# A change to a kernel

A Trainium2 kernel in Tile for eight cores. Each change is traced through the code before it is run; then its result is given, and at the end why.

## The inputs

From the reference program:

~~~python
D_MODEL = 1024
BATCH = 1
SEQ = 256
DEPTH = 2
D_PLE = 256
D_POOL = 512
D_CONV = D_MODEL - D_POOL
POOL_WINDOWS = (2, 4, 8, 16)
N_POOL_GROUPS = len(POOL_WINDOWS)
POOL_GROUP_DIM = D_POOL // N_POOL_GROUPS
CONV_WIDTH = 31
D_IN_PROJ = D_POOL + 2 * D_CONV
D_FF_DENSE = 2816
N_EXPERTS = 8
TOP_K = 2
D_FF_EXPERT = 3584
N_DENSE = (DEPTH + 1) // 2
N_MOE = DEPTH // 2
DEEPNORM_ALPHA = (2.0 * DEPTH) ** 0.25
DEEPNORM_BETA = (8.0 * DEPTH) ** -0.25
LN_EPS = 1e-5
kernel_name = "hybrid_pool_conformer_moe_deepnorm"
_drawn_inputs = setup_float32
def setup_float32(seed: int = 0) -> dict:
    key = jax.random.key(0)
    ks = iter(jax.random.split(key, 32))
    f32 = jnp.float32
    def nrm(shape, scale):
        return jax.random.normal(next(ks), shape, f32) * scale
    def gain(shape):
        return 1.0 + nrm(shape, 0.02)
    L = DEPTH
    return {
        "x": nrm((BATCH, SEQ, D_MODEL), 1.0),
        "p": nrm((DEPTH, BATCH, SEQ, D_PLE), 1.0),
        "w_in": nrm((L, D_MODEL, D_IN_PROJ), D_MODEL ** -0.5),
        "pool_w": nrm((L, N_POOL_GROUPS, POOL_GROUP_DIM, POOL_GROUP_DIM), POOL_GROUP_DIM ** -0.5),
        "pool_scale": gain((L, D_POOL)),
        "conv_w": nrm((L, CONV_WIDTH, D_CONV), CONV_WIDTH ** -0.5),
        "conv_b": nrm((L, D_CONV), 0.02),
        "conv_ln_g": gain((L, D_CONV)),
        "conv_ln_b": nrm((L, D_CONV), 0.02),
        "conv_pw": nrm((L, D_CONV, D_CONV), D_CONV ** -0.5),
        "w_out": nrm((L, D_MODEL, D_MODEL), DEEPNORM_BETA * D_MODEL ** -0.5),
        "ln1_g": gain((L, D_MODEL)),
        "ln1_b": nrm((L, D_MODEL), 0.02),
        "dense_w1": nrm((N_DENSE, D_MODEL, D_FF_DENSE), D_MODEL ** -0.5),
        "dense_w3": nrm((N_DENSE, D_MODEL, D_FF_DENSE), D_MODEL ** -0.5),
        "dense_w2": nrm((N_DENSE, D_FF_DENSE, D_MODEL), DEEPNORM_BETA * D_FF_DENSE ** -0.5),
        "router_w": nrm((N_MOE, D_MODEL, N_EXPERTS), D_MODEL ** -0.5),
        "exp_w1": nrm((N_MOE, N_EXPERTS, D_MODEL, D_FF_EXPERT), D_MODEL ** -0.5),
        "exp_w3": nrm((N_MOE, N_EXPERTS, D_MODEL, D_FF_EXPERT), D_MODEL ** -0.5),
        "exp_w2": nrm((N_MOE, N_EXPERTS, D_FF_EXPERT, D_MODEL), DEEPNORM_BETA * D_FF_EXPERT ** -0.5),
        "ln2_g": gain((L, D_MODEL)),
        "ln2_b": nrm((L, D_MODEL), 0.02),
        "ple_gate_w": nrm((L, D_MODEL, D_MODEL), D_MODEL ** -0.5),
        "ple_w": nrm((L, D_PLE, D_MODEL), DEEPNORM_BETA * D_PLE ** -0.5),
    }
def setup_float32(seed=0):
    import zlib
    import numpy as np
    out = dict(_drawn_inputs(seed))
    spreads = {}
    factors = {'pool_scale': 7.327, 'conv_b': 5.899, 'conv_ln_g': 7.109, 'conv_ln_b': 8.0}
    for name, (base, spread) in spreads.items():
        noise = np.random.default_rng([zlib.crc32(name.encode()), seed]).standard_normal(out[name].shape)
        drawn = base * np.exp(spread * noise) if base else spread * noise
        out[name] = __import__('jax').numpy.asarray(drawn.astype(out[name].dtype))
    for name, factor in factors.items():
        out[name] = (out[name] * factor).astype(out[name].dtype)
    return out
def setup_inputs():
    return {k: jnp.asarray(v).astype(jnp.bfloat16) for k, v in setup_float32(0).items()}
~~~

## The kernel

This version passes the check below.

~~~python
import numpy as np
import ml_dtypes
from concourse import mybir
import concourse.bass as bass
ACT = mybir.ActivationFunctionType
OP = mybir.AluOpType
BF = mybir.dt.bfloat16
F32 = mybir.dt.float32
F32R = mybir.dt.float32r
AX = mybir.AxisListType
ALPHA = 4.0 ** 0.25
EPS = 1e-5
G = [list(range(8))]
def input_shard_spec():
    c = ("core_a", "core_b", "hbm")
    return {
        "pool_w": (None, ("core_a", "core_b"), None, "hbm"),
        "pool_scale": (None, c),
        "conv_w": (None, None, c),
        "conv_b": (None, c),
        "dense_w1": (None, None, c),
        "dense_w3": (None, None, c),
        "dense_w2": (None, c, None),
        "exp_w1": (None, c, None, None),
        "exp_w3": (None, c, None, None),
        "exp_w2": (None, c, None, None),
    }
def _consts():
    bf = ml_dtypes.bfloat16
    ident = np.eye(128, dtype=np.float32)
    band = np.zeros((4, 128, 2, 256), np.float32)
    for g, w in enumerate((2, 4, 8, 16)):
        m = np.zeros((256, 256), np.float32)
        for t in range(256):
            lo = max(0, t - w + 1)
            m[lo : t + 1, t] = 1.0 / min(t + 1, w)
            m[t, t] -= 1.0
        band[g] = m.reshape(2, 128, 256).transpose(1, 0, 2)
    tri = np.triu(np.ones((128, 128), np.float32), 1)
    iota = np.broadcast_to(np.arange(256, dtype=np.float32) - 256.0, (128, 256))
    iota8 = np.broadcast_to(np.arange(8, dtype=np.float32), (128, 8))
    misc = np.concatenate([ident, tri, iota, iota8], axis=1).astype(bf)
    return misc, band.astype(bf)
def kernel(tc, ins, outs):
    nc = tc.nc
    misc_np, band_np = _consts()
    misc_d = nc.inline_tensor(misc_np, name="c_misc")
    band_d = nc.inline_tensor(band_np, name="c_band")
    pid = nc.sync.partition_id()
    pidv = nc.vector.partition_id()
    chain = []
    gates = []
    DEPTH = 4
    SY = mybir.DependencyInfo(mybir.DependencyClass.Sync, mybir.DependencyReason.DATA)
    def load(out, in_):
        d = nc.sync.dma_start(out=out, in_=in_)
        chain.append(d)
        return d
    def wload(out, in_):
        d = nc.sync.dma_start(out=out, in_=in_)
        if len(chain) >= DEPTH:
            tc.add_manual_dep(d.ins, chain[-DEPTH].ins.name, SY, reason="pace")
        while gates:
            tc.add_manual_dep(d.ins, gates.pop().ins.name, SY, reason="gate")
        chain.append(d)
        return d
    from contextlib import ExitStack
    with ExitStack() as es:
        cp = es.enter_context(tc.sbuf_pool(name="const", bufs=1))
        wp = es.enter_context(tc.sbuf_pool(name="wts", bufs=1))
        ap = es.enter_context(tc.sbuf_pool(name="act", bufs=1))
        a2 = es.enter_context(tc.sbuf_pool(name="act2", bufs=2))
        xp = es.enter_context(tc.sbuf_pool(name="xch", bufs=4))
        ep = es.enter_context(tc.sbuf_pool(name="exp", bufs=8))
        pp = es.enter_context(tc.psum_pool(name="ps", bufs=4))
        acc_p = es.enter_context(tc.psum_pool(name="psacc", bufs=1))
        es.enter_context(
            tc.manual_schedule(engines={mybir.EngineType.PE, mybir.EngineType.Activation, mybir.EngineType.DVE, mybir.EngineType.SP})
        )
        nc.scalar.preload_act_table(ACT.Silu)
        x_nat = xp.tile([128, 2, 1024], BF, name="x_nat", tag="X")
        xv = ins["x"][0].rearrange("(b p) c -> p b c", p=128)
        misc = cp.tile([128, 520], BF, name="misc")
        nc.scalar.dma_start(out=misc[:], in_=misc_d[:, :])
        for b in range(2):
            load(x_nat[:, b, :], xv[:, b, :])
        ident = misc[:, 0:128]
        tri = misc[:, 128:256]
        iota = misc[:, 256:512]
        iota8 = misc[:, 512:520]
        win, winp = [None] * 2, [None] * 2
        def load_vg(i, f):
            w = wp.tile([128, 8, 128], BF, name="win_vg", tag="win_vg")
            src = ins["w_in"][i].rearrange("(k p) c -> p k c", p=128)
            f(w[:, :, 0:64], src[:, :, bass.ds(pid * 64 + 512, 64)])
            f(w[:, :, 64:128], src[:, :, bass.ds(pid * 64 + 1024, 64)])
            win[i] = w
        def load_wpl(i, f):
            src = ins["w_in"][i].rearrange("(k p) c -> p k c", p=128)
            wpl = wp.tile([128, 8, 128], BF, name="win_p", tag="win_p")
            f(wpl[:], src[:, :, bass.ds((pid // 2) * 128, 128)])
            winp[i] = wpl
        load_vg(0, load)
        load_wpl(0, load)
        cw = cp.tile([31, 2, 64], BF, name="cw")
        nc.scalar.dma_start(out=cw[:], in_=ins["conv_w"].rearrange("i k c -> k i c"))
        band = cp.tile([128, 2, 256], BF, name="band")
        load(band[:], band_d[bass.ds(pid // 2, 1), :, :, :].rearrange("o p b t -> p (o b) t"))
        GBO = cp.tile([2, 2, 128], BF, name="GBO")
        for q, n in enumerate(("ln2_g", "ln2_b")):
            nc.sync.dma_start(out=GBO[q : q + 1], in_=ins[n][:, bass.ds(pid * 128, 128)].unsqueeze(0))
        vecB = cp.tile([36, 128], BF, name="vecB")
        nc.gpsimd.memset(vecB[:], 0.0)
        nc.gpsimd.dma_start(out=vecB[32:34, 0:64], in_=ins["conv_b"][:, :])
        nc.gpsimd.dma_start(out=vecB[34:36, 0:64], in_=ins["pool_scale"][:, :])
        for j, n in enumerate(("conv_ln_g", "conv_ln_b")):
            nc.gpsimd.dma_start(out=vecB[16 * j : 16 * j + 16, 64:128], in_=ins[n].rearrange("i (r c) -> (i r) c", c=64))
        vecA = cp.tile([64, 128], BF, name="vecA")
        for j, n in enumerate(("ln1_g", "ln1_b", "ln2_g", "ln2_b")):
            nc.gpsimd.dma_start(out=vecA[16 * j : 16 * j + 16, :], in_=ins[n].rearrange("i (k c) -> (i k) c", c=128))
        p_nat = cp.tile([128, 2, 2, 256], BF, name="p_nat")
        nc.gpsimd.dma_start(out=p_nat[:], in_=ins["p"][:, 0].rearrange("i (b t) c -> t i b c", t=128))
        rw8 = cp.tile([8, 128, 8], BF, name="rw8")
        nc.gpsimd.dma_start(out=rw8[:], in_=ins["router_w"][0].rearrange("(k p) e -> k p e", p=128))
        plw, WM, WC = [None] * 2, [None] * 2, [None] * 2
        def load_mix(i, rest=True):
            t = a2.tile([128, 64], BF, name="plw", tag="plw")
            wload(t[:], ins["pool_w"][i, 0])
            plw[i] = t
            t = wp.tile([128, 8, 1024], BF, name="WM", tag="WM")
            srcw = ins["w_out"][i, 0:512].rearrange("(r p) c -> p r c", p=64)
            for h in range(2):
                wload(t[0:64, 4 * h : 4 * h + 4], srcw[:, 4 * h : 4 * h + 4])
            WM[i] = t
            if rest:
                load_cpw(i)
            WC[i] = wp.tile([128, 4, 1024], BF, name="WC", tag="WC")
        def load_cpw(i):
            wload(WM[i][64:128, :, 0:512], ins["conv_pw"][i].rearrange("(r p) c -> p r c", p=64))
        def load_wc(i, h):
            srcw = ins["w_out"][i, 512:1024].rearrange("(k p) c -> p k c", p=128)
            wload(WC[i][:, 2 * h : 2 * h + 2], srcw[:, 2 * h : 2 * h + 2])
        load_mix(0)
        DN = wp.tile([128, 8704], BF, name="DN", tag="DN")
        dw1 = DN[:, 0:2816].rearrange("p (k c) -> p k c", k=8)
        dw3 = DN[:, 2816:5632].rearrange("p (k c) -> p k c", k=8)
        dw2 = DN[:, 5632:8704].rearrange("p (k c) -> p k c", k=3)
        def load_dense():
            wload(dw1, ins["dense_w1"][0].rearrange("(k p) c -> p k c", p=128))
            wload(dw3, ins["dense_w3"][0].rearrange("(k p) c -> p k c", p=128))
        def load_dw2a():
            wload(dw2[:, 0:2, :], ins["dense_w2"][0, 0:256].rearrange("(k p) c -> p k c", p=128))
        def load_dw2b():
            wload(dw2[0:96, 2, :], ins["dense_w2"][0, 256:352])
        ple_w = [None] * 2
        def load_ple(i):
            g = wp.tile([128, 8, 128], BF, name="gw", tag="gw")
            w = wp.tile([128, 2, 128], BF, name="pw", tag="pw")
            wload(g[:], ins["ple_gate_w"][i].rearrange("(k p) c -> p k c", p=128)[:, :, bass.ds(pid * 128, 128)])
            wload(w[:], ins["ple_w"][i].rearrange("(k p) c -> p k c", p=128)[:, :, bass.ds(pid * 128, 128)])
            ple_w[i] = g, w
        ew = []
        pieces = [(c, j) for c in range(14) for j in range(3)]
        def load_pieces(n):
            for _ in range(n):
                c, j = pieces.pop(0)
                if j == 0:
                    ew.append((
                        ep.tile([128, 8, 256], BF, name="ew1", tag="ew1"),
                        ep.tile([128, 8, 256], BF, name="ew3", tag="ew3"),
                        ep.tile([128, 2, 1024], BF, name="ew2", tag="ew2"),
                    ))
                t = ew[c][j]
                if j < 2:
                    src = ins[("exp_w1", "exp_w3")[j]][0, 0, :, c * 256 : (c + 1) * 256].rearrange("(k p) f -> p k f", p=128)
                else:
                    src = ins["exp_w2"][0, 0, c * 256 : (c + 1) * 256, :].rearrange("(k p) f -> p k f", p=128)
                wload(t[:], src)
        onesb = cp.tile([128, 128], BF, name="onesb")
        nc.vector.memset(onesb[:], 1.0)
        ones512 = cp.tile([128, 128], BF, name="ones512")
        nc.vector.memset(ones512[:], 1.0 / 512)
        ones1024 = cp.tile([128, 128], BF, name="ones1024")
        nc.vector.memset(ones1024[:], 1.0 / 1024)
        po = [[acc_p.tile([128, 512], F32, name=f"po{jb}{q}") for q in range(2)] for jb in range(2)]
        def warm(n):
            for _ in range(n):
                nc.tensor.matmul(
                    po[0][0][:].rearrange("p (a f) -> p a f", a=4), onesb[:], onesb[:].unsqueeze(1).to_broadcast([128, 4, 128]),
                    start=True, stop=True,
                )
        warm(6)
        sls = []
        for q in range(3):
            t = cp.tile([128, 256], F32, name=f"esl{q}")
            nc.gpsimd.memset(t[:], 0.0)
            sls.append(t)
        I2 = cp.tile([128, 64], BF, name="I2")
        nc.vector.tensor_add(I2[:], ident[:, 0:64], ident[:, 64:128])
        wT = cp.tile([128, 2, 16], BF, name="wT")
        nc.vector.memset(wT[:], 0.0)
        D = []
        def build_D(i, eng):
            d = cp.tile([128, 16, 64], BF, name=f"D{i}")
            eng.tensor_tensor(
                d[:],
                I2[:].unsqueeze(1).to_broadcast([128, 16, 64]),
                wT[:, i, :].unsqueeze(2).to_broadcast([128, 16, 64]),
                OP.mult,
            )
            D.append(d)
        X = xp.tile([128, 8, 256], BF, name="X0", tag="X")
        for q in range(4):
            pt = pp.tile([128, 2, 256], BF, name="pt", tag="mm")
            for b in range(2):
                for k2 in range(2):
                    k = q * 2 + k2
                    nc.tensor.transpose(pt[:, k2, b * 128 : (b + 1) * 128], x_nat[:, b, k * 128 : (k + 1) * 128], ident)
            if q % 2 == 0:
                nc.vector.tensor_copy(X[:, 2 * q : 2 * q + 2, :], pt[:])
            else:
                nc.scalar.copy(X[:, 2 * q : 2 * q + 2, :], pt[:])
        pt = pp.tile([64, 2, 32], BF, name="ptc", tag="mm")
        for i in range(2):
            nc.tensor.transpose(pt[:, i, 0:31], cw[:, i, :], ident[0:31, 0:31])
        nc.scalar.mul(wT[0:64, :, :], pt[:].rearrange("p i (k o) -> p i k o", o=2)[:, :, :, 0], 0.5)
        nc.scalar.mul(wT[64:128, :, 0:15], pt[:, :, 0:30].rearrange("p i (k o) -> p i k o", o=2)[:, :, :, 1], 0.5)
        build_D(0, nc.vector)
        VA = cp.tile([128, 64], F32, name="VA")
        VB = cp.tile([128, 36], F32, name="VB")
        VAb = cp.tile([128, 64], BF, name="VAb")
        m01 = cp.tile([128, 2], F32, name="m01")
        pT = []
        rwf = cp.tile([128, 8, 8], F32, name="rwf")
        def params_b():
            pt = pp.tile([128, 36], BF, name="ptv", tag="mm")
            nc.tensor.transpose(pt[:], vecB[:], ident[0:36, 0:36])
            nc.vector.tensor_copy(VB[:], pt[:])
        def params_a():
            pt = pp.tile([128, 64], BF, name="ptv", tag="mm")
            nc.tensor.transpose(pt[:], vecA[:], ident[0:64, 0:64])
            nc.vector.tensor_copy(VA[:], pt[:])
            nc.vector.tensor_copy(VAb[:], pt[:])
            nc.vector.tensor_copy(m01[:], ident[:, 0:2])
            own_tokens(X, xf0)
            load_wc(0, 0)
            load_wc(0, 1)
            load_dense()
        def params():
            for i in range(2):
                pt = pp.tile([128, 2, 256], BF, name="ptp", tag="mm")
                for k in range(2):
                    for b in range(2):
                        nc.tensor.transpose(pt[:, k, b * 128 : (b + 1) * 128], p_nat[:, i, b, k * 128 : (k + 1) * 128], ident)
                t = cp.tile([128, 2, 256], BF, name=f"pT{i}")
                nc.scalar.mul(t[:], pt[:], 0.5)
                pT.append(t)
            pt = pp.tile([128, 8, 8], BF, name="ptr", tag="mm")
            for e in range(8):
                nc.tensor.transpose(pt[:, e, :], rw8[:, :, e], ident[0:8, 0:8])
            nc.vector.tensor_copy(rwf[:].rearrange("p k e -> p e k"), pt[:])
            build_D(1, nc.gpsimd)
            for q in range(2):
                nc.vector.memset(po[1][q][:], 0.0)
        def coll(out, in_, **kw):
            with tc.collective(replica_groups=G, shared_outs=[out], sems=1) as cc:
                (recv,) = cc.sems
                inc = cc.remote_dma_broadcast_einops(out, in_, remote_sem=recv, **kw)
                cc.wait_inc(recv, inc, acquire=[out])
        def coll_tok(out, in_):
            with tc.collective(replica_groups=G, shared_outs=[out], sems=1) as cc:
                (recv,) = cc.sems
                inc = 0
                for b in range(2):
                    inc += cc.remote_dma_broadcast_einops(
                        out[:, b], in_[16 * b : 16 * b + 16], remote_sem=recv, repeat="R j f -> S (R j) f"
                    )
                cc.wait_inc(recv, inc, acquire=[out])
        def own_tokens(X, dst):
            v = X[:].rearrange("p k (b r j) -> p k b r j", b=2, r=8)
            dv = dst[:].rearrange("p k (b j) -> p k b j", b=2)
            for b in range(2):
                nc.vector.tensor_copy(dv[:, :, b, :], v[:, :, b, bass.ds(pidv, 1), :].rearrange("p k o j -> p k (o j)"))
        def ln_tail(sl, z, T, g, b, outs_):
            n_ = sl.stop - sl.start
            bt = lambda a: a.unsqueeze(1).to_broadcast([n_, 8, 32])
            bc = lambda a: a.unsqueeze(2).to_broadcast([n_, 8, 32])
            mm = ap.tile([128, 32], F32, name="mm", tag="mm")[sl]
            nc.vector.tensor_copy(mm, T[:, 0, :])
            ve = ap.tile([128, 32], F32, name="ve", tag="ve")[sl]
            nc.vector.tensor_mul(ve, mm, mm)
            nc.vector.scalar_tensor_tensor(ve, T[:, 1, :], EPS, ve, OP.add, OP.subtract)
            nc.vector.tensor_scalar(ve, ve, EPS, None, OP.max)
            sd = ap.tile([128, 32], F32, name="sd", tag="sd")[sl]
            nc.scalar.activation(sd, ve, ACT.Sqrt)
            nc.scalar.preload_act_table(ACT.Silu)
            nz = ap.tile([128, 8, 32], F32, name="nz", tag="nz")[sl]
            nc.vector.tensor_sub(nz, z, bt(mm))
            nc.vector.tensor_mul(nz, nz, bc(g))
            rs = ap.tile([128, 32], F32, name="rs", tag="rs")[sl]
            nc.vector.reciprocal(rs, sd)
            nc.vector.tensor_mul(nz, nz, bt(rs))
            return [nc.vector.tensor_add(o, nz, bc(b)) for o in outs_][0]
        bt = lambda a: a.unsqueeze(1).to_broadcast([128, 8, 32])
        bc = lambda a: a.unsqueeze(2).to_broadcast([128, 8, 32])
        def resid_z(xf, pm, jn, i):
            c0 = jn * 32 + i * 8
            z = ap.tile([128, 8, 32], F32, name="z", tag="z")
            nc.vector.scalar_tensor_tensor(z[:], xf, ALPHA, pm, OP.mult, OP.add)
            sq = ap.tile([128, 8, 32], BF, name="sq", tag="sq")
            nc.scalar.activation(sq[:], z[:], ACT.Square)
            zg = a2.tile([128, 8, 32], BF, name="zgb", tag="xb")
            zi = nc.vector.tensor_mul(zg[:], z[:], bc(VA[:, c0 : c0 + 8]))
            zb = ap.tile([128, 8, 32], BF, name="zb", tag="zb")
            nc.vector.tensor_copy(zb[:], z[:])
            T = pp.tile([128, 2, 32], F32, name="T", tag="mm")
            for r in range(8):
                nc.tensor.matmul(T[:, 1, :], ones1024[:], sq[:, r, :], start=(r == 0), stop=False, skip_group_check=True)
            for r in range(8):
                nc.tensor.matmul(T[:, 0, :], ones1024[:], zb[:, r, :], start=False, stop=(r == 7), skip_group_check=True)
            ST = a2.tile([128, 48], F32, name="ST", tag="ST")
            nm = ap.tile([128, 32], F32, name="nm", tag="mm")
            nc.vector.tensor_scalar(nm[:], T[:, 0, :], -1.0, None, OP.mult)
            ve = ap.tile([128, 32], F32, name="ve", tag="ve")
            nc.vector.tensor_mul(ve[:], nm[:], nm[:])
            nc.vector.scalar_tensor_tensor(ve[:], T[:, 1, :], EPS, ve[:], OP.add, OP.subtract)
            nc.vector.tensor_scalar(ve[:], ve[:], EPS, None, OP.max)
            sd = ap.tile([128, 32], F32, name="sd", tag="sd")
            nc.scalar.activation(sd[:], ve[:], ACT.Sqrt)
            nc.scalar.preload_act_table(ACT.Silu)
            cb0 = ap.tile([128, 32], F32, name="cb0", tag="cb0")
            nc.vector.tensor_scalar(cb0[:], nm[:], m01[:, 0:1], None, OP.mult)
            nc.vector.reciprocal(ST[:, 0:32], sd[:])
            si = nc.vector.scalar_tensor_tensor(ST[:, 32:48].bitcast(BF), sd[:], m01[:, 1:2], cb0[:], OP.mult, OP.add)
            return z, zg, ST, nm, zi, si
        def coll2(o1, i1, o2, i2):
            with tc.collective(replica_groups=G, shared_outs=[o1, o2], sems=2) as cc:
                s1, s2 = cc.sems
                n1 = cc.remote_dma_broadcast_einops(o1, i1, remote_sem=s1, repeat="R p f -> S p R f")
                n2 = cc.remote_dma_broadcast_einops(o2, i2, remote_sem=s2, repeat="R p f -> S p R f")
                cc.wait_inc(s1, n1, acquire=[o1])
                cc.wait_inc(s2, n2, acquire=[o2])
        def send_z(zg, ST, name):
            Z = xp.tile([128, 8, 8, 32], BF, name=name, tag="X")
            S = ap.tile([128, 8, 48], F32, name="STr", tag="STr")
            coll2(Z[:].rearrange("p r k t -> p r (k t)"), zg[:].rearrange("p k t -> p (k t)"), S[:], ST[:])
            return Z, S
        def gb_rows(dst, w, c0, n):
            pr_ = pp.tile([2, n], F32, name="gbr", tag="mm")
            for k in range(8):
                nc.tensor.matmul(pr_[:], VAb[:, c0 + k : c0 + k + 17 : 16], w[:, k, :], start=(k == 0), stop=(k == 7))
            nc.vector.tensor_copy(dst, pr_[:])
        def mixer(i, xk, n4, xo, post, post2):
            pvg = pp.tile([128, 256], F32, name="pvg", tag="mm")
            for k in range(8):
                nc.tensor.matmul(n4(pvg[:]), win[i][:, k, :], xk(k), start=(k == 0), stop=(k == 7))
            sg = ap.tile([64, 256], F32, name="sg", tag="sg")
            nc.scalar.activation(sg[:], pvg[64:128, :], ACT.Tanh, scale=0.5)
            V2 = ap.tile([128, 288], BF, name="V2", tag="V2")
            nc.gpsimd.memset(V2[:, 0:30], 0.0)
            nc.gpsimd.memset(V2[64:128, 284:288], 0.0)
            nc.gpsimd.memset(V2[0:64, 284:288], 0.0)
            nc.vector.scalar_tensor_tensor(V2[0:64, 30:286], sg[:], 1.0, pvg[0:64, :], OP.add, OP.mult)
            nc.vector.tensor_copy(V2[64:128, 29:285], V2[0:64, 30:286])
            pu = pp.tile([128, 256], F32, name="pu", tag="mm")
            for k in range(8):
                nc.tensor.matmul(n4(pu[:]), winp[i][:, k, :], xk(k), start=(k == 0), stop=(k == 7))
            u = ap.tile([128, 256], BF, name="u", tag="u")
            nc.scalar.copy(u[:], pu[:])
            py = pp.tile([64, 256], F32, name="py", tag="mm")
            for k in range(8):
                nc.tensor.matmul(py[:], D[i][:, k, :], V2[:, 2 * k : 2 * k + 256], start=(k == 0), stop=False)
            post()
            pd = pp.tile([128, 2, 64], F32, name="pd", tag="mm")
            for b in range(2):
                nc.tensor.matmul(pd[:, b, :], u[:, b * 128 : (b + 1) * 128], plw[i][:], start=(b == 0), stop=(b == 1), skip_group_check=True)
            for k in range(8, 16):
                nc.tensor.matmul(py[:], D[i][:, k, :], V2[:, 2 * k : 2 * k + 256], start=False, stop=(k == 15))
            d = ap.tile([128, 2, 64], BF, name="d", tag="d")
            nc.vector.tensor_copy(d[:], pd[:])
            ym = ap.tile([128, 8, 32], BF, name="ym", tag="ym")
            perm = lambda a: a.rearrange("p s (b j) -> p b s j", b=2)
            nat = lambda a: a.rearrange("p (b s j) -> p b s j", b=2, s=8)
            nc.scalar.activation(perm(ym[64:128]), nat(py[:]), ACT.Identity, bias=VB[0:64, 32 + i : 33 + i])
            nc.scalar.preload_act_table(ACT.Sqrt)
            ppo = pp.tile([64, 256], F32, name="ppo", tag="mm")
            for b in range(2):
                nc.tensor.matmul(ppo[:], d[:, b, :], band[:, b, :], start=(b == 0), stop=(b == 1))
            gates.append(nc.vector.tensor_scalar(perm(ym[0:64]), nat(ppo[:]), VB[0:64, 34 + i : 35 + i], None, OP.mult))
            YA = a2.tile([128, 8, 32], BF, name="YA", tag="YA")
            coll(YA[:], ym[:], rearrange="R p S t -> S p R t")
            post2()
            warm(4)
            yc = YA[64:128]
            sq = ap.tile([128, 8, 32], BF, name="sqc", tag="sq")
            nc.scalar.activation(sq[64:128], yc, ACT.Square)
            T = pp.tile([128, 2, 32], F32, name="Tc", tag="mm")
            for r in range(8):
                nc.tensor.matmul(T[:, 0, :], ones512[64:128], YA[64:128, r, :], start=(r == 0), stop=False, skip_group_check=True)
            for r in range(8):
                nc.tensor.matmul(T[:, 1, :], ones512[64:128], sq[64:128, r, :], start=False, stop=(r == 7), skip_group_check=True)
            pm = pp.tile([128, 8, 32], F32, name="pm", tag="mm")
            for m in range(8):
                for r in range(8):
                    nc.tensor.matmul(
                        pm[:, m, :], WM[i][0:64, r, m * 128 : (m + 1) * 128], YA[0:64, r, :],
                        start=(m == 0 and r == 0), stop=False, skip_group_check=True,
                    )
            warm(3)
            sn = ap.tile([128, 8, 32], F32, name="sn", tag="sn")
            ln_tail(slice(64, 128), yc, T[64:128], VB[64:128, i * 8 : i * 8 + 8], VB[64:128, 16 + i * 8 : 24 + i * 8], [sn[64:128]])
            s = ap.tile([128, 8, 32], BF, name="s", tag="s")
            nc.scalar.activation(s[64:128], sn[64:128], ACT.Silu)
            nc.scalar.preload_act_table(ACT.Sqrt)
            pc = pp.tile([128, 4, 32], F32, name="pc", tag="mm")
            for m in range(4):
                for r in range(8):
                    nc.tensor.matmul(
                        pc[:, m, :], WM[i][64:128, r, m * 128 : (m + 1) * 128], s[64:128, r, :],
                        start=(m == 0 and r == 0), stop=(m == 3 and r == 7), skip_group_check=True,
                    )
            yv = ap.tile([128, 4, 32], BF, name="yv", tag="yv")
            nc.vector.tensor_copy(yv[:], pc[:])
            for m in range(8):
                for k in range(4):
                    nc.tensor.matmul(
                        pm[:, m, :], WC[i][:, k, m * 128 : (m + 1) * 128], yv[:, k, :],
                        start=False, stop=(m == 7 and k == 3), skip_group_check=True,
                    )
            return pm
        def resid_ln(xf, pm, jn, i, f32_first=False, gate=False, f32=True):
            zb = ap.tile([128, 8, 32], BF, name="zb", tag="zb")
            nc.vector.scalar_tensor_tensor(zb[:], xf, ALPHA, pm, OP.mult, OP.add)
            sq = ap.tile([128, 8, 32], BF, name="sq", tag="sq")
            nc.scalar.activation(sq[:], zb[:], ACT.Square)
            z = ap.tile([128, 8, 32], F32, name="z", tag="z")
            nc.vector.scalar_tensor_tensor(z[:], xf, ALPHA, pm, OP.mult, OP.add)
            T = pp.tile([128, 2, 32], F32, name="T", tag="mm")
            for r in range(8):
                nc.tensor.matmul(T[:, 0, :], ones1024[:], zb[:, r, :], start=(r == 0), stop=False, skip_group_check=True)
            for r in range(8):
                nc.tensor.matmul(T[:, 1, :], ones1024[:], sq[:, r, :], start=False, stop=(r == 7), skip_group_check=True)
            warm(5)
            xo = ap.tile([128, 8, 32], F32, name="xn", tag="xn")
            c0 = jn * 32 + i * 8
            xb = a2.tile([128, 8, 32], BF, name="xb", tag="xb")
            o = [xo[:]] if f32_first else [xb[:], xo[:]] if f32 else [xb[:]]
            first = ln_tail(slice(0, 128), z[:], T[:], VA[:, c0 : c0 + 8], VA[:, c0 + 16 : c0 + 24], o)
            if gate:
                gates.append(first)
            if f32_first:
                nc.scalar.copy(xb[:], xo[:])
            return xo, xb
        def reduce_scatter(pf_bf, mid):
            rc = xp.tile([128, 8, 256], BF, name="rc", tag="X")
            nc.scalar.preload_act_table(ACT.Sqrt)
            coll(rc[:], pf_bf[:], rearrange="R p S t -> S p R t")
            mid()
            warm(4)
            ps = pp.tile([128, 256], F32, name="rs_ps", tag="mm")
            for r in range(8):
                nc.tensor.matmul(ps[:], ident, rc[:, r, :], start=(r == 0), stop=(r == 7))
            return ps[:].rearrange("p (m t) -> p m t", m=8)
        xf0 = ap.tile([128, 8, 32], F32, name="xo", tag="xo")
        pm = mixer(0, lambda k: X[:, k, :], lambda a: a, xf0, params_b, params_a)
        z1, zg1, ST1, nm1, zi, si = resid_z(xf0[:], pm[:], 0, 0)
        gates.append(zi)
        load_dw2a()
        gates.append(si)
        load_dw2b()
        load_ple(0)
        load_vg(1, wload)
        load_wpl(1, wload)
        load_mix(1, rest=False)
        X1, S1 = send_z(zg1, ST1, "X1")
        x1 = ap.tile([128, 8, 32], F32, name="xn", tag="xn")
        nc.vector.tensor_add(x1[:], z1[:], bt(nm1[:]))
        nc.vector.tensor_mul(x1[:], x1[:], bc(VA[:, 0:8]))
        nc.vector.tensor_mul(x1[:], x1[:], bt(ST1[:, 0:32]))
        nc.vector.tensor_add(x1[:], x1[:], bc(VA[:, 16:24]))
        wr = cp.tile([2, 2, 352], BF, name="wr")
        gb_rows(wr[:, 0, :], dw1, 0, 352)
        gb_rows(wr[:, 1, :], dw3, 0, 352)
        warm(3)
        h = ap.tile([128, 3, 256], BF, name="h", tag="hd")
        r8 = lambda a: a.rearrange("p (r t) -> p r t", r=8)
        h13s = []
        for m in range(3):
            mm = 128 if m < 2 else 96
            h13 = pp.tile([128, 2, 256], F32, name="h13", tag="mm")
            for j, w in enumerate((dw1, dw3)):
                for k in range(8):
                    nc.tensor.matmul(
                        r8(h13[0:mm, j, :]), w[:, k, m * 128 : m * 128 + mm], X1[:, :, k, :],
                        start=(j == 0 and k == 0), stop=False, skip_group_check=True,
                    )
            h13s.append(h13)
        for m in range(3):
            mm = 128 if m < 2 else 96
            for j in range(2):
                nc.tensor.matmul(
                    r8(h13s[m][0:mm, j, :]), wr[:, j, m * 128 : m * 128 + mm], S1[0:2, :, 32:48].bitcast(BF),
                    start=False, stop=True, skip_group_check=True,
                )
            rsx = S1[0:mm, :, 0:32]
            a1 = ap.tile([128, 256], F32, name="a1", tag=("P", "Pg")[m % 2])
            nc.vector.tensor_mul(r8(a1[0:mm]), r8(h13s[m][0:mm, 0, :]), rsx)
            sl = a2.tile([128, 256], F32, name="sl", tag="sl")
            nc.scalar.activation(sl[0:mm], a1[0:mm], ACT.Silu)
            a3 = ap.tile([128, 256], F32, name="a3", tag=("Sm", "t2")[m % 2])
            nc.vector.tensor_mul(r8(a3[0:mm]), r8(h13s[m][0:mm, 1, :]), rsx)
            (nc.vector if m == 2 else nc.gpsimd).tensor_mul(h[0:mm, m, :], sl[0:mm], a3[0:mm])
        params()
        def evac_pf(pf, pa, c2):
            o = pf[:].rearrange("p s (m t) -> p m s t", m=8)[:, 2 * c2 : 2 * c2 + 2]
            src = pa[:].rearrange("p j (s t) -> p j s t", s=8)
            if c2 % 2 == 0:
                return nc.vector.tensor_copy(o, src)
            return nc.scalar.copy(o, src)
        pf = xp.tile([128, 8, 256], BF, name="pf", tag="X")
        for c2 in range(4):
            pa = pp.tile([128, 2, 256], F32, name="pa", tag="mm")
            for j in range(2):
                c = c2 * 2 + j
                for m in range(3):
                    mm = 128 if m < 2 else 96
                    nc.tensor.matmul(pa[:, j, :], dw2[0:mm, m, c * 128 : (c + 1) * 128], h[0:mm, m, :], start=(m == 0), stop=(m == 2))
            last = evac_pf(pf, pa, c2)
        gates.append(last)
        load_cpw(1)
        OD = wp.tile([128, 8704], BF, name="OD", tag="DN")
        O = [OD[:, 0:1024], OD[:, 1024:2048]]
        nc.gpsimd.memset(O[1], 0.0)
        NB = 8
        pqs = []
        wg2 = cp.tile([2, 2, 128], BF, name="wg2")
        def ple_pre(i):
            pq = pp.tile([128, 256], F32, name="pq", tag="mm")
            for k in range(2):
                nc.tensor.matmul(pq[:], ple_w[i][1][:, k, :], pT[i][:, k, :], start=(k == 0), stop=(k == 1))
            t = ap.tile([128, 256], F32, name="pqs", tag="pqs")
            nc.vector.tensor_copy(t[:], pq[:])
            pqs.append(t)
            gb_rows(wg2[:, i, :], ple_w[i][0], 32 + i * 8, 128)
        def ple(i, zg, ST):
            Y2, S2 = send_z(zg, ST, "Y2")
            warm(4)
            Y2v = Y2[:].rearrange("p r k (b j) -> p k b r j", b=2)
            S2v = S2[:, :, 0:32].rearrange("p r (b j) -> p b r j", b=2)
            S2c = S2[0:2, :, 32:48].bitcast(BF).rearrange("p r (b j) -> p b r j", b=2)
            pg = pp.tile([128, 2, 256], F32, name="pg", tag="mm")
            for k in range(8):
                nc.tensor.matmul(n4(pg[:, 0, :]), ple_w[i][0][:, k, :], Y2v[:, k], start=(k == 0), stop=False, skip_group_check=True)
            warm(4)
            nc.tensor.matmul(n4(pg[:, 0, :]), wg2[:, i, :], S2c, start=False, stop=False, skip_group_check=True)
            nc.tensor.matmul(n4(pg[:, 1, :]), GBO[:, i, :], S2c, start=False, stop=True, skip_group_check=True)
            zo = ap.tile([128, 256], F32, name="zo", tag="sn")
            for b in range(2):
                nc.vector.tensor_copy(
                    n4(zo[:])[:, b], Y2v[:, bass.ds(pidv, 1), b].rearrange("p o r j -> p (o r) j")
                )
            ga_ = ap.tile([128, 256], F32, name="ga_", tag="tg1")
            nc.vector.tensor_mul(n4(ga_[:]), n4(pg[:, 0, :]), S2v)
            tg = ap.tile([128, 256], F32, name="tg", tag="nz")
            nc.scalar.activation(tg[:], ga_[:], ACT.Tanh, scale=0.5)
            nc.vector.tensor_add(zo[:], pg[:, 1, :], zo[:])
            nc.vector.tensor_mul(n4(zo[:]), n4(zo[:]), S2v)
            t2 = ap.tile([128, 256], F32, name="t2", tag="t2")
            nc.vector.scalar_tensor_tensor(t2[:], tg[:], 1.0, pqs[i][:], OP.add, OP.mult)
            y3b = ap.tile([128, 256], BF, name="y3b", tag="x3b")
            gates.append(nc.vector.tensor_add(y3b[:], zo[:], t2[:]))
            return y3b
        n4 = lambda a: a.rearrange("p (b r j) -> p b r j", b=2, r=8)
        ps = reduce_scatter(pf, lambda: ple_pre(0))
        _, zg2, ST2, _, zi, si = resid_z(x1[:], ps, 1, 0)
        gates.append(zi)
        load_wc(1, 0)
        gates.append(si)
        load_wc(1, 1)
        load_pieces(1)
        x3b = ple(0, zg2, ST2)
        X3 = xp.tile([128, 8, 256], BF, name="X3", tag="X")
        coll(X3[:], x3b[:], repeat="R p f -> S p R f")
        load_pieces(3)
        warm(5)
        x3 = ap.tile([128, 8, 32], F32, name="x3", tag="xo")
        def fill1():
            own_tokens(X3, x3)
            load_pieces(8)
            load_ple(1)
        pm = mixer(1, lambda k: X3[:, k, :], lambda a: a, x3, lambda: None, fill1)
        y1, y1b = resid_ln(x3[:], pm[:], 0, 1, f32_first=True)
        pl = pp.tile([32, 8], F32, name="pl", tag="mm")
        for k in range(8):
            nc.tensor.matmul(pl[:], y1[:, k, :], rwf[:, k, :], start=(k == 0), stop=(k == 7))
        yt = ap.tile([32, 8, 128], BF, name="yt", tag="yt")
        ptys = []
        for hh_ in range(2):
            pty = pp.tile([32, 4, 128], BF, name="pty", tag="mm")
            for k in range(4):
                nc.tensor.transpose(pty[:, k, :], y1b[:, 4 * hh_ + k, :], ident)
            ptys.append(pty)
        nc.scalar.copy(yt[:, 0:4], ptys[0][:])
        L = ap.tile([32, 8], F32, name="L", tag="L")
        nc.vector.tensor_copy(L[:], pl[:])
        m8 = ap.tile([32, 8], F32, name="m8", tag="m8")
        i8 = ap.tile([32, 8], mybir.dt.uint32, name="i8", tag="i8")
        nc.vector.max(m8[:], L[:])
        dm = ap.tile([32, 1], F32, name="dm", tag="dm")
        nc.vector.tensor_sub(dm[:], m8[:, 0:1], m8[:, 1:2])
        nc.vector.max_index(i8[:], m8[:], L[:])
        i8f = ap.tile([32, 8], F32, name="i8f", tag="i8f")
        nc.vector.tensor_copy(i8f[:], i8[:])
        th = ap.tile([32, 1], F32, name="th", tag="th")
        nc.scalar.activation(th[:], dm[:], ACT.Tanh, scale=0.5)
        nc.scalar.copy(yt[:, 4:8], ptys[1][:])
        w12 = ap.tile([32, 2], F32, name="w12", tag="w12")
        nc.vector.tensor_scalar(w12[:, 0:1], th[:], 0.5, 0.5, OP.mult, OP.add)
        nc.vector.tensor_scalar(w12[:, 1:2], th[:], -0.5, 0.5, OP.mult, OP.add)
        ga = ap.tile([32, 8], F32, name="ga", tag="ga")
        gb = ap.tile([32, 8], F32, name="gb", tag="gb")
        nc.vector.tensor_scalar(ga[:], iota8[0:32], i8f[:, 0:1], w12[:, 0:1], OP.is_equal, OP.mult)
        nc.vector.tensor_scalar(gb[:], iota8[0:32], i8f[:, 1:2], w12[:, 1:2], OP.is_equal, OP.mult)
        gates.append(nc.vector.tensor_add(ga[:], ga[:], gb[:]))
        load_pieces(12)
        GA = ap.tile([128, 2, 8], F32, name="GA", tag="GA")
        XT = xp.tile([128, 2, 1024], BF, name="XT", tag="X")
        ytf = yt[:].rearrange("p k c -> p (k c)")
        with tc.collective(replica_groups=G, shared_outs=[XT[:], GA[:]], sems=2) as cc:
            sx, sg = cc.sems
            ix = ig = 0
            for b in range(2):
                ix += cc.remote_dma_broadcast_einops(XT[:, b], ytf[16 * b : 16 * b + 16], remote_sem=sx, repeat="R j f -> S (R j) f")
            for b in range(2):
                ig += cc.remote_dma_broadcast_einops(GA[:, b], ga[16 * b : 16 * b + 16], remote_sem=sg, repeat="R j f -> S (R j) f")
            cc.wait_inc(sg, ig, acquire=[GA[:]])
            cc.wait_inc(sx, ix, acquire=[XT[:]])
        warm(4)
        hps = []
        for q in range(3):
            t = pp.tile([128, 2, 256], F32, name="eh13", tag="mm")
            nc.scalar.activation(t[:, 1, :], iota, ACT.Copy, scale=0.0)
            hps.append(t)
        gap_ = GA[:, :, bass.ds(pidv, 1)].rearrange("p b o -> p (b o)")
        mkb = ap.tile([128, 2], BF, name="mkb", tag="mkb")
        nc.vector.tensor_scalar(mkb[:], gap_, 0.0, None, OP.is_gt)
        gate = ap.tile([128, 2], F32, name="gate", tag="gate")
        nc.vector.tensor_copy(gate[:], gap_)
        pr = pp.tile([128, 4], F32, name="pr", tag="mm")
        nc.tensor.matmul(pr[:, 2:3], onesb[:], mkb[:, 0:1], start=True, stop=False, skip_group_check=True)
        nc.tensor.matmul(pr[:, 2:3], onesb[:], mkb[:, 1:2], start=False, stop=False, skip_group_check=True)
        nc.tensor.matmul(pr[:, 0:1], tri, mkb[:, 0:1], start=False, stop=False, skip_group_check=True)
        nc.tensor.matmul(pr[:, 1:2], onesb[:], mkb[:, 0:1], start=False, stop=False, skip_group_check=True)
        nc.tensor.matmul(pr[:, 1:2], tri, mkb[:, 1:2], start=False, stop=True, skip_group_check=True)
        cnt = ap.tile([1, 2], mybir.dt.int32, name="cnt", tag="cnt")
        nc.vector.tensor_scalar(cnt[:, 0:1], pr[0:1, 2:3], 1.0, None, OP.max)
        nc.vector.tensor_scalar(cnt[:, 1:2], pr[0:1, 2:3], 128.0, 511.0, OP.is_gt, OP.mult)
        rk = ap.tile([128, 2], F32, name="rk", tag="rk")
        nc.vector.scalar_tensor_tensor(rk[:], mkb[:], -256.0, pr[:, 0:2], OP.mult, OP.add)
        P = ap.tile([128, 2, 256], BF, name="P", tag="P")
        Pg = ap.tile([128, 2, 256], BF, name="Pg", tag="Pg")
        for b in range(2):
            nc.vector.tensor_scalar(P[:, b, :], iota, rk[:, b : b + 1], None, OP.is_equal)
        dyn = {}
        for en, eng in (("pe", nc.tensor), ("act", nc.scalar), ("dve", nc.vector)):
            rn = eng.value_load(cnt[0:1, 0:1], min_val=1, max_val=256)
            rb = eng.value_load(cnt[0:1, 1:2], min_val=0, max_val=511)
            regs = [eng.shape_register(q) for q in range(3)]
            if en == "pe":
                eng.move_shape(regs, [[(1, rn)], [(1, rb + 1)], [(1, (rb + 1) // 2 + 1 - (rb + 1) // 512)]])
            else:
                eng.move_shape(regs, [[(1, rn)], [(1, rn), (256, 2)], [(1, rb + 1)]])
            dyn[en] = regs
        dy = lambda a, en, j=0: a.shape_from_register(dyn[en][j])
        for b in range(2):
            nc.gpsimd.tensor_scalar(Pg[:, b, :], iota, rk[:, b : b + 1], gate[:, b : b + 1], OP.is_equal, OP.mult)
        XG = xp.tile([128, 8, 256], BF, name="XG", tag="X")
        for kp in range(4):
            if kp < 2:
                pa = po[0][kp][:].rearrange("p (j t) -> p j t", j=2)
            else:
                pa = pp.tile([128, 2, 256], F32, name="pxg", tag="mm")[:]
            for j in range(2):
                k = kp * 2 + j
                for b in range(2):
                    nc.tensor.matmul(dy(pa[:, j, :], "pe"), XT[:, b, k * 128 : (k + 1) * 128], dy(P[:, b, :], "pe"), start=(b == 0), stop=(b == 1))
            if kp % 2 == 1:
                nc.vector.tensor_copy(dy(XG[:, 2 * kp : 2 * kp + 2, :], "dve", 1), dy(pa, "dve", 1))
            else:
                nc.scalar.activation(dy(XG[:, 2 * kp : 2 * kp + 2, :], "act", 1), dy(pa, "act", 1), ACT.Copy)
        NF = 28
        def up(f):
            a, b3, _ = ew[f // 2]
            h13 = hps[f % 3]
            ff = f % 2
            for j, w in enumerate((a, b3)):
                for k in range(8):
                    nc.tensor.matmul(dy(h13[:, j, :], "pe"), w[:, k, ff * 128 : (ff + 1) * 128], dy(XG[:, k, :], "pe"), start=(k == 0), stop=(k == 7))
            sl = sls[f % 3]
            nc.scalar.activation(dy(sl[:], "act"), dy(h13[:, 0, :], "act"), ACT.Silu)
            hh = a2.tile([128, 256], BF, name="ehh", tag="ehh")
            nc.vector.tensor_mul(hh[:], sl[:], h13[:, 1, :])
            return hh
        def down(f, hh):
            e2 = ew[f // 2][2]
            ff = f % 2
            for q in range(2):
                nc.tensor.matmul(
                    po[0][q][:], hh[:, 0:128], e2[:, ff, q * 512 : (q + 1) * 512],
                    start=(f == 0), stop=(f == NF - 1), skip_group_check=True,
                )
            for q in range(2):
                nc.tensor.matmul(
                    dy(po[1][q][:], "pe", 1), hh[:, 128:256], dy(e2[:, ff, q * 512 : (q + 1) * 512], "pe", 1),
                    start=(f == 0), stop=(f == NF - 1), skip_group_check=True,
                )
        prev = None
        for f in range(NF):
            hh = up(f)
            if prev is not None:
                down(f - 1, prev)
                if f % 2 == 0 and (f - 1) // 2 + NB < 14:
                    load_pieces(3)
            prev = hh
            if f == 3:
                ptS = pp.tile([128, 2, 256], BF, name="ptS", tag="mm")
                for jb in range(2):
                    for b in range(2):
                        nc.tensor.transpose(ptS[:, jb, b * 128 : (b + 1) * 128], Pg[:, b, jb * 128 : (jb + 1) * 128], ident)
                Sm = ap.tile([128, 2, 256], BF, name="Sm", tag="Sm")
                for jb in range(2):
                    nc.scalar.copy(
                        Sm[:, jb].rearrange("p (s b j) -> p b s j", s=8, b=2), ptS[:, jb].rearrange("p (b s j) -> p b s j", s=8, b=2)
                    )
        down(NF - 1, prev)
        nc.vector.tensor_copy(O[0][:, 0:512], po[0][0][:])
        nc.scalar.copy(O[0][:, 512:1024], po[0][1][:])
        nc.vector.tensor_copy(dy(O[1][:, 0:512], "dve", 2), dy(po[1][0][:], "dve", 2))
        nc.scalar.activation(dy(O[1][:, 512:1024], "act", 2), dy(po[1][1][:], "act", 2), ACT.Copy)
        pf = xp.tile([128, 8, 256], BF, name="pf2", tag="X")
        for c2 in range(4):
            pa = pp.tile([128, 2, 256], F32, name="pa2", tag="mm")
            for j in range(2):
                c = c2 * 2 + j
                nc.tensor.matmul(pa[:, j, :], O[0][:, c * 128 : (c + 1) * 128], Sm[:, 0, :], start=True, stop=False)
                nc.tensor.matmul(dy(pa[:, j, :], "pe", 2), O[1][:, c * 128 : (c + 1) * 128], dy(Sm[:, 1, :], "pe", 2), start=False, stop=True)
            evac_pf(pf, pa, c2)
        ps = reduce_scatter(pf, lambda: ple_pre(1))
        _, zg4, ST4, _, _, _ = resid_z(y1[:], ps, 1, 1)
        y3b = ple(1, zg4, ST4)
        ot = ap.tile([128, 2, 128], BF, name="ot", tag="yt")
        for b in range(2):
            pt = pp.tile([128, 128], BF, name="ptf", tag="mm")
            nc.tensor.transpose(pt[:], y3b[:, b * 128 : (b + 1) * 128], ident)
            (nc.vector.tensor_copy, nc.scalar.copy)[b](ot[:, b, :], pt[:])
        OUTt = xp.tile([128, 2, 8, 128], BF, name="OUT", tag="X")
        coll(OUTt[:], ot[:], repeat="R p b f -> S p b R f")
        OUT = OUTt[:].rearrange("p b r f -> p b (r f)")
        ov = outs[0][0].rearrange("(b p) c -> p b c", p=128)
        nc.sync.dma_start(out=ov[:, 0, :], in_=OUT[:, 0])
        nc.scalar.dma_start(out=ov[:, 1, :], in_=OUT[:, 1])
~~~

## The check

Each version is built for the chip and then run in the instruction-level simulator with its race detector on. The run must end, and the outputs must be finite and agree with the reference within bounds. A version can fail by a data race, a semaphore race, a deadlock, NaN or inf, wrong values, a read of memory that it has not written, or a refusal by the build. The simulator fills memory that was never written with NaN and refuses most reads of bytes that still belong to an earlier tile. Tile gives a tile its slot at its first write; tiles of one tag take their slots in the order in which the code first writes them, while other ready work may be reordered; a deadlock over slots is found when the kernel is built.

## Change 1, to the kernel above

~~~diff
--- before.py
+++ after.py
@@ -478,15 +478,25 @@
         nc.vector.tensor_mul(x1[:], x1[:], bc(VA[:, 0:8]))
         nc.vector.tensor_mul(x1[:], x1[:], bt(ST1[:, 0:32]))
         nc.vector.tensor_add(x1[:], x1[:], bc(VA[:, 16:24]))
-        wr = cp.tile([2, 2, 352], BF, name="wr")
-        gb_rows(wr[:, 0, :], dw1, 0, 352)
-        gb_rows(wr[:, 1, :], dw3, 0, 352)
-        warm(3)
+        MM = (128, 128, 96)
+        rowc = pp.tile([128, 6, 2], F32, name="rowc", tag="mm")
+        for j, w in enumerate((dw1, dw3)):
+            for m in range(3):
+                for k in range(8):
+                    nc.tensor.matmul(
+                        rowc[0 : MM[m], 2 * m + j, :], w[:, k, m * 128 : m * 128 + MM[m]], VAb[:, k : k + 17 : 16],
+                        start=(j == 0 and m == 0 and k == 0), stop=(j == 1 and m == 2 and k == 7), skip_group_check=True,
+                    )
+            if j == 0:
+                warm(3)
+        rowb = cp.tile([128, 6, 2], BF, name="rowb")
+        nc.scalar.copy(rowb[:], rowc[:])
+        wr = cp.tile([2, 6, 128], BF, name="wr")
         h = ap.tile([128, 3, 256], BF, name="h", tag="hd")
         r8 = lambda a: a.rearrange("p (r t) -> p r t", r=8)
         h13s = []
-        for m in range(3):
-            mm = 128 if m < 2 else 96
+        def d_up(m):
+            mm = MM[m]
             h13 = pp.tile([128, 2, 256], F32, name="h13", tag="mm")
             for j, w in enumerate((dw1, dw3)):
                 for k in range(8):
@@ -495,11 +505,11 @@
                         start=(j == 0 and k == 0), stop=False, skip_group_check=True,
                     )
             h13s.append(h13)
-        for m in range(3):
-            mm = 128 if m < 2 else 96
+        def d_fix(m):
+            mm = MM[m]
             for j in range(2):
                 nc.tensor.matmul(
-                    r8(h13s[m][0:mm, j, :]), wr[:, j, m * 128 : m * 128 + mm], S1[0:2, :, 32:48].bitcast(BF),
+                    r8(h13s[m][0:mm, j, :]), wr[:, 2 * m + j, 0:mm], S1[0:2, :, 32:48].bitcast(BF),
                     start=False, stop=True, skip_group_check=True,
                 )
             rsx = S1[0:mm, :, 0:32]
@@ -509,8 +519,24 @@
             nc.scalar.activation(sl[0:mm], a1[0:mm], ACT.Silu)
             a3 = ap.tile([128, 256], F32, name="a3", tag=("Sm", "t2")[m % 2])
             nc.vector.tensor_mul(r8(a3[0:mm]), r8(h13s[m][0:mm, 1, :]), rsx)
-            (nc.vector if m == 2 else nc.gpsimd).tensor_mul(h[0:mm, m, :], sl[0:mm], a3[0:mm])
-        params()
+            return sl, a3
+        def d_h(m, sl, a3):
+            nc.vector.tensor_mul(h[0 : MM[m], m, :], sl[0 : MM[m]], a3[0 : MM[m]])
+        d_up(0)
+        ptw = pp.tile([2, 6, 128], BF, name="ptw", tag="mm")
+        for q in range(6):
+            nc.tensor.transpose(ptw[:, q, 0 : MM[q // 2]], rowb[0 : MM[q // 2], q, :], ident[0 : MM[q // 2], 0 : MM[q // 2]])
+        nc.scalar.copy(wr[:, 0:4, :], ptw[:, 0:4, :])
+        nc.scalar.copy(wr[:, 4:6, 0:96], ptw[:, 4:6, 0:96])
+        d_up(1)
+        f0 = d_fix(0)
+        d_up(2)
+        f1 = d_fix(1)
+        d_h(0, *f0)
+        d_h(1, *f1)
+        f2 = d_fix(2)
+        warm(1)
+        d_h(2, *f2)
         def evac_pf(pf, pa, c2):
             o = pf[:].rearrange("p s (m t) -> p m s t", m=8)[:, 2 * c2 : 2 * c2 + 2]
             src = pa[:].rearrange("p j (s t) -> p j s t", s=8)
@@ -571,7 +597,7 @@
             gates.append(nc.vector.tensor_add(y3b[:], zo[:], t2[:]))
             return y3b
         n4 = lambda a: a.rearrange("p (b r j) -> p b r j", b=2, r=8)
-        ps = reduce_scatter(pf, lambda: ple_pre(0))
+        ps = reduce_scatter(pf, lambda: (params(), ple_pre(0)))
         _, zg2, ST2, _, zi, si = resid_z(x1[:], ps, 1, 0)
         gates.append(zi)
         load_wc(1, 0)
~~~

### Trace

1. Hunks in order.
   - Hunk 1 drops the two `gb_rows` calls for `dw1` and `dw3`. It adds `rowc` (PSUM, tag "mm", [128,6,2] F32), `rowb` (const, bf16) and a reshaped `wr` [2,6,128]. The former first loop becomes `d_up(m)`.
   - Hunk 2 turns the second loop into `d_fix(m)` and re-indexes `wr` as `wr[:, 2*m+j, 0:mm]`.
   - Hunk 3 adds `d_h` on VectorE (two of the three products were on GpSimd), `ptw` (tag "mm"), six transposes and two copies into `wr`. It interleaves up and fix steps and removes `params()` from this place.
   - Hunk 4 calls `params()` inside the `mid` of the first `reduce_scatter`, before `ple_pre(0)`.

2. `rowc` matmul shapes. `w[:, k, m*128 : m*128+MM[m]]` is stationary, with K=128 and 128, 128 or 96 columns. `VAb[:, k:k+17:16]` is moving and takes columns k and k+16, two values. The output is `rowc[0:MM[m], 2*m+j, :]`, two fp32 columns. For m=2 the slice is 256:352, inside the 352 columns of `dw1`. The operands are legal: bf16 in SBUF, fp32 in PSUM.

3. Does the single `start` spoil the six groups? The first matmul (j=0, m=0, k=0) covers 128 partitions, so it clears the bits of the bank in all four quadrants, as the Trainium skill's PSUM page states. Group (m=1, j=0) then meets clear bits in columns 4:6 and overwrites on k=0, then adds for k=1..7. Group (m=2, j=1) does the same in columns 10:12. `warm(3)` writes `po[0][0]`, another bank. The sums come out right.

4. Which bytes of `rowc` are written? In columns:
   - q=0,1 (m=0) cover columns 0:4 on partitions 0..127.
   - q=2,3 (m=1) cover columns 4:8 on partitions 0..127.
   - q=4,5 (m=2) cover columns 8:12 on partitions 0..95 only, since `MM[2]` is 96.

   Partitions 96..127 of columns 8:12 get no data from any matmul. The first `start` clears bits there, but the skill says it clears bits and not data. The three written quadrants for m=2 end exactly at partition 96.

5. What reads them? `nc.scalar.copy(rowb[:], rowc[:])` reads all [128,6,2], including `rowc[96:128, 4:6, :]`. No memset or other write of `rowc` stands before that copy. "mm" has 4 slots and has been through many tiles by then (`pt`, `pvg`, `pm`, `T` and others). Those 32 partitions × 16 bytes therefore hold either an earlier tile's data or the NaN fill.

   Does the later slicing save it? `rowb[0:MM[q//2], q, :]` limits the transposes to 96 rows for q=4,5, so the stray values never reach `wr`. But the copy itself already reads them, and the check refuses most reads of bytes that still belong to an earlier tile. Program order offers no writer, so this happens on every schedule.

6. Transposes. Input `rowb[0:128, q, :]` is [128,2] and gives `ptw[:, q, 0:128]`, [2,128] bf16. For q=4,5 it is [96,2] to [2,96] with a 96×96 identity. Output runs are even and start on 4-byte boundaries (q*256 bytes), so each element lands at its own address. The copies out of `ptw` read `[:, 0:4, :]` in full and `[:, 4:6, 0:96]`, exactly the written part. `d_fix(2)` reads `wr[:, 4+j, 0:96]`, also written. The restriction applied here is the one absent on `rowc`.

7. "mm" slots in order of first write: `rowc`, h13_0, `ptw`, h13_1, h13_2. The fifth needs one of four slots back. `rowc` is free once `rowb` is copied on ScalarE. That copy is issued before d_up(2) and waits only on the `rowc` matmuls, so no cycle arises. The `pa` tiles then need `ptw` and h13_0, which are freed by the `wr` copies and f0.

8. SBUF tags with one or two slots. a1_2 (tag "P") waits for Silu 0 to finish reading a1_0. a3_2 (tag "Sm") and sl_2 ("sl", two slots) wait for `d_h(0)`. VectorE issues f0, f1, d_h(0), d_h(1), f2 in that order, so the release precedes the request. No deadlock.

9. `params()` moved. `pT[0]` is appended and written before `ple_pre(0)` reads it, since the lambda's tuple runs left to right. `D[1]` and `rwf` are first read in `mixer(1)` and the router. `po[1]` is memset before its first read, in the final evacuation. Its "mm" tiles `ptp`, `ptp`, `ptr` are drained by copies before `pq` and `gbr` need slots. In `d_h`, both inputs start at partition 0.

10. Space, in bytes per partition, padded to 32, before the change: const 20384, wts 48640, xch 16384, exp 98304, act 22688, act2 5760, total 212160. The limit is about 208 KiB. `wr` grows from 1408 to 1536 and `rowb` adds 32, giving 212320. It fits.

11. Weighing. Slots, flags, indices, tags and space all close. The remaining finding is step 5: `rowc[96:128, 4:6, :]` is read by the ScalarE copy with no writer under that tile. It is certain on every schedule and is met in the dense block, before any output exists. NaN is the alternative reading if the slot bytes were never touched, but the refused read comes first. The forecast is a failure by a read of unwritten or stale tile memory.

Verdict before the run: it reads memory that it has not written, or goes out of bounds (chance of passing: 5 in 100).

### Result

The version read memory that it had not written, or went out of bounds.

~~~text
concourse.bass_interp.WorkerFailure: Worker process crashed during simulation: 1 (exit code 1), 2 (exit code 1), 3 (exit code 1), 4 (exit code 1), 5 (exit code 1), 6 (exit code 1), 7 (exit code 1), 8 (exit code 1)
Worker 1 raised RuntimeError: Attempt to read data for psum tensor rowc_553 (id: 21) accessed memory that's potentially conflicting with
- Tc_312 (line 397, id: 17)
(The other workers' errors are in this exception's `raised`, and on stderr.)
~~~

## Trying a fix

Step 5 found this fault: `rowc_553` (id 21) is the PSUM tile that `nc.scalar.copy(rowb[:], rowc[:])` reads whole, and `Tc_312` (line 397, id 17) is the earlier "mm" tile still owning the unwritten bytes. The repair must copy only written rows; the `ptw` copies already do.

~~~diff
--- before.py
+++ after.py
@@ -491,5 +491,6 @@
                 warm(3)
         rowb = cp.tile([128, 6, 2], BF, name="rowb")
-        nc.scalar.copy(rowb[:], rowc[:])
+        nc.scalar.copy(rowb[:, 0:4, :], rowc[:, 0:4, :])
+        nc.scalar.copy(rowb[0:96, 4:6, :], rowc[0:96, 4:6, :])
         wr = cp.tile([2, 6, 128], BF, name="wr")
         h = ap.tile([128, 3, 256], BF, name="h", tag="hd")
~~~

The two copies read exactly what the matmuls write: 128 partitions for q=0..3 and 96 for q=4,5. The transposes read no other part of `rowb`. No tile is added, so the space total stays, and both copies stand where the one stood, before `ptw`, so the `rowc` slot is still freed ahead of `d_up(2)`. The remaining risk is a fault later in the dense block, or in the moved `params()`, that the crash hid; steps 6 to 10 speak against one. Chance of passing: 90 in 100.

The patched version passed the check.

The run confirms that reading only the written rows removes the refused read, and that nothing behind it fails the check; the patched version was not run on a chip. The patch cures the fault, keeps every other part of the change and adds one ScalarE copy. "The repair must copy only written rows" is too strong: a VectorE memset of `rowc` before its matmuls would give the missing rows a writer. No run tested the other hunks of the change alone.

## Why change 1 failed

The deciding rule is the one stated with the check: most reads of bytes that still belong to an earlier tile are refused, this copy's among them, whether or not later code uses them. The removed code kept to it in `gb_rows`: each matmul there writes both partitions and all `n` columns of `pr_`, so the whole-tile copy `nc.vector.tensor_copy(dst, pr_[:])` found every byte written.

By the code a chip would not be harmed (not run): the stale values reach only `rowb[96:128, 4:6]`, which no transpose takes. Only the checker objects.

The trace in hindsight. Steps 4 and 5 hold and decided the case. Step 10's total of 212320 bytes recounts correctly. The result settles step 5's alternative between stale bytes and NaN fill: they were stale bytes. The patched version differs from the failing one only in the copy, and it passed, so the concerns closed in steps 3 and 6 to 10, on flags, transposes, slots, the moved `params()` and space, raised no failure in the simulator when taken together.

To carry over. When groups of unequal height share one PSUM tile, compare the partitions each group writes with those the evacuating copy reads; a full-tile copy reads the short group's missing rows even if later code slices them away.
